# A change to a kernel

A Trainium2 kernel in Tile. Each change is traced through the code before it is run; then its result is given, and at the end why.

## The inputs

From the reference program:

~~~python
D_MODEL = 1024
BATCH = 1
SEQ = 256
DEPTH = 2
GRID_W = 64
CTX_LEN = 256
N_EVEN = (DEPTH + 1) // 2
N_ODD = DEPTH // 2
EPS = 1e-6
A_CH = D_MODEL // 2
CONV_K = 31
B_CH = D_MODEL // 2
B_HEADS = 8
B_HD = B_CH // B_HEADS
CHUNK = 128
IN_E = 2 * A_CH + 2 * B_CH
QK_NOPE = 128
QK_ROPE = 64
V_HD = 128
MLA_HEADS = D_MODEL // V_HD
Q_RANK = 384
KV_RANK = 256
IN_O = Q_RANK + KV_RANK + QK_ROPE
ROPE_AXIS = QK_ROPE // 2
ROPE_FREQS = ROPE_AXIS // 2
ROPE_BASE = 10000.0
Q_BLOCK = 128
ATTN_SCALE = (QK_NOPE + QK_ROPE) ** -0.5
D_FF = 2816
N_EXPERTS = 8
TOP_K = 2
D_EXPERT = 3584
DEPTH_2 = 1
HEAD_DIM = 64
ATTN_SCALE_2 = HEAD_DIM ** -0.5
SWA_HEADS = 8
SWA_KV_HEADS = 2
SWA_WINDOW = 128
SWA_Q = SWA_HEADS * HEAD_DIM
SWA_KV = SWA_KV_HEADS * HEAD_DIM
SSM_WIDTH = 512
SSM_GROUP = 16
SSM_GROUPS = SSM_WIDTH // SSM_GROUP
SSM_STATE = 64
DT_MIN = 0.001
DT_MAX = 0.1
MOBA_HEADS = 8
MOBA_KV_HEADS = 2
MOBA_BLOCK = 256
MOBA_TOPK = 3
MOBA_Q_CHUNK = 64
MOBA_Q = MOBA_HEADS * HEAD_DIM
def setup_inputs(seed=0):
    out = dict(first_inputs(seed))
    for name, value in second_inputs(seed + 1).items():
        if name != "x":
            out[name + "_2"] = value
    return out
def setup_inputs(seed=0):
    import zlib
    import numpy as np
    out = dict(_drawn_inputs(seed))
    spreads = {}
    factors = {'e_conv_b': 8.0,
     'e_ln_a_g': 7.093,
     'e_ln_a_b': 7.167,
     'e_ln_v_g': 8.0,
     'e_ln_v_b': 8.0,
     'e_b_s': 8.0,
     'o_g_q': 8.0,
     'o_g_kv': 8.0,
     'norm_mix_2': 5.911,
     'sinks_2': 77.425,
     'lam_re_2': 64.0,
     'lam_im_2': 37.52,
     'log_step_2': 39.384,
     'b_re_2': 52.28,
     'b_im_2': 53.024,
     'c_re_2': 52.872,
     'c_im_2': 51.68,
     'norm_ffn_2': 8.721,
     'norm_final_2': 22.541}
    for name, (base, spread) in spreads.items():
        noise = np.random.default_rng([zlib.crc32(name.encode()), seed]).standard_normal(out[name].shape)
        drawn = base * np.exp(spread * noise) if base else spread * noise
        out[name] = __import__('jax').numpy.asarray(drawn.astype(out[name].dtype))
    for name, factor in factors.items():
        out[name] = (out[name] * factor).astype(out[name].dtype)
    return out
~~~

## The kernel

This version passes the check below. Parts that the changes do not touch are left out, as marked.

~~~python
import math
from contextlib import ExitStack
from itertools import chain
import numpy as np
import concourse.bass as bass
import concourse.tile as tile
from concourse import mybir
from concourse.bass import ds
F32 = mybir.dt.float32
F32R = mybir.dt.float32r
I32 = mybir.dt.int32
AF = mybir.ActivationFunctionType
ALU = mybir.AluOpType
AX = mybir.AxisListType
ET = mybir.EngineType
# ... lines 16 to 21 left out
        self.at = {}
        self.parts = []
# ... lines 24 to 26 left out
        self.at[name] = (self.n, arr.shape[1])
# ... lines 28 to 38 left out
def pack(inp):
# ... lines 40 to 63 left out
    xs = np.stack([f["x"][0, :128], f["x"][0, 128:], f["ctx"][0, :128], f["ctx"][0, 128:]], axis=1)
# ... lines 65 to 79 left out
    out["eff13"] = np.stack([np.concatenate([blk(w1, slice(c * 128, c * 128 + 128)),
                                             blk(w3, slice(c * 128, c * 128 + 128))], axis=1) for c in range(22)])
    u = []
    for c0, c1 in FF_GROUPS:
        for d in range(2):
            for c in range(c0, c1, 2):
                u.append(blk(w2[c * 128:(c + 2) * 128], slice(d * 512, d * 512 + 512)))
# ... lines 87 to 91 left out
    for cs in (kv, np.arange(384)):
        for h in range(2):
            u.append(blk(w[h * 512:(h + 1) * 512], cs))
# ... lines 95 to 97 left out
    out["ouqn"] = np.stack([np.concatenate(nope[4 * i:4 * i + 4], axis=1) for i in range(2)])
    rp = []
    for c in range(4):
        for pm in (np.arange(64), perm):
            rp.append(blk(w, np.concatenate([2 * c * 192 + 128 + pm, (2 * c + 1) * 192 + 128 + pm])))
    out["ouqr"] = np.stack([np.concatenate(rp[4 * i:4 * i + 4], axis=1) for i in range(2)])
    w = f["o_w_ukv"][0]
    kc = [blk(w, slice(h * 256, h * 256 + 128)) for h in range(8)]
    vc = [blk(w, np.concatenate([np.arange(h * 256 + 128, h * 256 + 256) for h in range(4 * b, 4 * b + 4)]))
          for b in range(2)]
    out["oukv"] = np.stack([np.concatenate(vc, axis=1), np.concatenate(kc, axis=1)])
# ... lines 109 to 113 left out
    moe = np.empty((8, 42, 128, 2048), np.float32)
    for e in range(8):
        for b in range(7):
            cs = slice(b * 512, (b + 1) * 512)
            for z, w in enumerate((w1[e], w3[e])):
                for h in range(2):
                    moe[e, b * 4 + z * 2 + h] = blk(w[h * 512:(h + 1) * 512], cs)
        for u in range(14):
            moe[e, 28 + u] = blk(w2[e][u * 256:(u + 1) * 256])
    out["moe"] = moe
    r8 = np.arange(8, dtype=np.float32)
    tri = (r8[None, :] < r8[:, None]).astype(np.float32)
    out["cmoe"] = np.concatenate([
        np.broadcast_to(tri.reshape(1, 64), (128, 64)), np.broadcast_to(r8, (128, 8)),
# ... lines 128 to 134 stand in the diff
        z = np.zeros((2, 64, 16, 2, 16), np.float32)
        for g in range(2):
            z[g, :, :, g, :] = v[:, g].transpose(1, 0, 2)
        return z.reshape(128, 512)
    out["ssmp"] = np.stack([pad_states(f["b_re_2"][0]), pad_states(f["b_im_2"][0]),
                            pad_states(f["c_re_2"][0].transpose(0, 2, 1)),
                            pad_states(f["c_im_2"][0].transpose(0, 2, 1))], axis=1)
    w = f["w_in_2"][0]
    hd = lambda o, c: np.concatenate([np.arange(o + c * 64, o + c * 64 + 64),
                                      np.arange(o + (c + 4) * 64, o + (c + 4) * 64 + 64)])
    ch = [np.arange(768 + c * 128, 896 + c * 128) for c in range(4)]
    ch += [np.arange(512, 640)] + [hd(0, c) for c in range(4)]
    ch += [np.arange(1792, 1920)] + [hd(1280, c) for c in range(4)]
    out["w2in"] = np.stack([np.concatenate([blk(w, ch[2 * i]), blk(w, ch[2 * i + 1])], axis=1) for i in range(7)]
# ... lines 149 to 155 left out
    for d in range(4):
        u.append(np.concatenate([gch(0, 2 * d), gch(0, 2 * d + 1)], axis=1))
        u.append(np.concatenate([gch(2, 2 * d), gch(2, 2 * d + 1)], axis=1))
        u.append(np.concatenate(two(ws, d) + two(wm, d), axis=1))
    wg = f["w_glu_2"][0]
    for z in range(2):
        u.append(np.concatenate([blk(wg, slice(c * 128 + o, c * 128 + o + 128))
                                 for c in (2 * z, 2 * z + 1) for o in (0, 512)], axis=1))
    for d in range(4):
        u.append(np.concatenate([gch(1, 2 * d), gch(1, 2 * d + 1)], axis=1))
    for d in range(2):
        u.append(np.concatenate(two(wb, 2 * d) + two(wb, 2 * d + 1), axis=1))
    w = f["w_out_2"][0]
    for d in range(2):
        for h in range(2):
            u.append(blk(w[h * 512:(h + 1) * 512], slice(d * 512, d * 512 + 512)))
    out["w2mix"] = np.stack(u)
    w1, w2 = f["w_ff1_2"][0], f["w_ff2_2"][0]
    out["w2ff"] = np.stack([z for i in range(16) for z in (
        np.concatenate([blk(w1, slice(c * 128, c * 128 + 128)) for c in (2 * i, 2 * i + 1)], axis=1),
        blk(w2[i * 256:(i + 1) * 256]))])
    q = np.arange(128, dtype=np.float32)
    own = np.where(q[:, None] >= q[None, :], q[:, None] - q[None, :], np.float32(1e30))
    prev = q[:, None] - q[None, :] + 128
    win = np.where(prev < 128, prev, np.float32(1e30))
    out["dist"] = np.stack([np.concatenate([own, win, own], axis=1), np.concatenate([own, prev, own], axis=1)], axis=1)
    t = np.arange(256)
    pos = np.stack([t // 64, t % 64], axis=1).astype(np.float32)
    inv = (np.float32(10000.0) ** (-np.arange(16, dtype=np.float32) / np.float32(16))).astype(np.float32)
    ang = (pos[:, :, None, None] * inv) * np.ones((1, 1, 2, 1), np.float32)
    cs = np.cos(ang.astype(np.float32)).reshape(256, 64)
    sn = (np.sin(ang.astype(np.float32)) * np.array([-1.0, 1.0], np.float32)[None, None, :, None]).reshape(256, 64)
    out["ropen"] = np.stack([z.reshape(2, 128, 64).transpose(1, 0, 2) for z in (cs, sn)], axis=1)
    out["ropet"] = np.stack([np.concatenate([z.T, z.T], axis=0) for z in (cs, sn)], axis=1)
    return {k: np.ascontiguousarray(v, dtype=np.float32) for k, v in out.items()}
# ... lines 191 to 196 stand in the diff
class K:
    def __init__(self, nc, tc, a, es):
        self.nc, self.tc, self.a, self.es = nc, tc, a, es
        self.spare = None
        self.rings, self.turn = [], 0
    def pool(self, name, bufs=1, **kw):
        return self.es.enter_context(self.tc.tile_pool(name=name, bufs=bufs, **kw))
    def unit(self, src, n=2048):
        if self.spare is not None:
            raw = self.spare()
        else:
            pool, name = self.rings[self.turn % len(self.rings)]
            self.turn += 1
            raw = pool.tile([128, 2048], F32, name=name)
        self.nc.sync.dma_start(raw[:, :n], src)
        return raw
    def split(self, src, n):
        h = self.whl.tile([128, 1024], F32R, name="wh")
        l = self.whl.tile([128, 1024], F32R, name="wl")
        self.nc.scalar.copy(h[:, :n], src)
        self.nc.vector.tensor_sub(l[:, :n], src, h[:, :n].bitcast(F32))
        return h[:, :n], l[:, :n]
    def halves(self, src, n=1024):
        raw = self.unit(src, 2 * n)
        return [self.split(raw[:, h * n:(h + 1) * n], n) for h in range(2)]
    def mm3(self, ps, s, m, first, last):
        mm = self.nc.tensor.matmul
        mm(ps, s[0], m[0], start=first, stop=False)
        mm(ps, s[0], m[1], start=False, stop=False)
        mm(ps, s[1], m[0], start=False, stop=last)
    def rsqrt(self, v, n):
# ... lines 228 to 236 left out
        for _ in range(3):
# ... lines 238 to 255 left out
        for _ in range(3):
# ... lines 257 to 265 left out
    def four(self):
        return ([self.pO.tile([128, 512], F32, name="psO") for _ in range(2)]
                + [self.pA.tile([128, 512], F32, name="psA") for _ in range(2)])
# ... lines 269 to 273 left out
def run(gen, n=None):
    while n is None or n > 0:
        if next(gen, None) is None:
            return
        n = n and n - 1
def ada_part(k, l, i):
    nc, a = k.nc, k.a
    ps = k.pT.tile([128, 512], F32, name="psT")
    for kc in range(8):
        raw = k.unit(a["w_ada"][l, kc * 128:(kc + 1) * 128, i * 2048:(i + 1) * 2048])
# ... lines 284 to 288 left out
    for j in range(4):
        src = a["b_ada"][l, i * 2048 + j * 512:i * 2048 + (j + 1) * 512].unsqueeze(0)
# ... lines 291 to 293 left out
    pt = k.pT.tile([128, 512], F32, name="psT")
# ... lines 295 to 332 left out
        k.nc.vector.tensor_scalar(d, k.ident, rs, None, op0=ALU.mult)
        return d
def mod_T(k, sums, A, B, H, L, by_tile=True):
# ... lines 336 to 340 left out
    for g, d2 in order:
        sl = slice(g * 256, (g + 1) * 256)
        if g not in dg:
            dg[g] = [sums.diag(2 * g + t) for t in range(2)]
        ps = k.pA.tile([128, 512], F32, name="psA")
# ... lines 346 to 351 left out
        for z in range(2):
            d = 2 * d2 + z
            zs = slice(z * 256, (z + 1) * 256)
# ... lines 355 to 362 left out
def layer0_mixer(k):
# ... lines 364 to 374 left out
    w0 = k.halves(a["ein"][0])
# ... lines 376 to 390 left out
            ps = k.pA.tile([128, 512], F32, name="psA") if c else k.pO.tile([128, 512], F32, name="psO")
# ... lines 392 to 401 left out
    for b in (1, 0):
        pss = [k.pA.tile([128, 512], F32, name="psA") for _ in range(2)] + [
            (k.pA if b else k.pO).tile([128, 512], F32, name="psA" if b else "psO") for _ in range(2)]
        for h in range(2):
            raw = k.unit(a["ein"][4 + 2 * b + h])
            for q in range(2):
                w = k.split(raw[:, q * 1024:(q + 1) * 1024], 1024)
                for kk in range(2):
                    kc = h * 4 + q * 2 + kk
                    sl = slice(kk * 512, (kk + 1) * 512)
                    for t in range(4):
                        ts_ = slice(t * 128, (t + 1) * 128)
# ... lines 414 to 436 left out
    pcv = k.pA.tile([128, 512], F32, name="psA")
# ... lines 438 to 446 left out
        sl = slice(t, t + 256)
# ... lines 448 to 466 left out
    at = []
    for t in range(4):
        ps = (k.pO if t % 2 else k.pT).tile([128, 512], F32, name="psO" if t % 2 else "psT")
# ... lines 470 to 480 left out
        ps = k.pT.tile([128, 512], F32, name="psT")
# ... lines 482 to 484 left out
        nc.scalar.activation(s, ps, AF.Silu, scale=lg[:, c:c + 1], bias=lb[:, c:c + 1])
# ... lines 486 to 489 left out
        ps = k.pA.tile([128, 512], F32, name="psA")
# ... lines 491 to 495 left out
        ps = k.pA.tile([128, 512], F32, name="psA")
# ... lines 497 to 500 left out
    def out_part(d, h, pss, tmajor=False):
        raw = k.unit(a["ewout"][2 * d + h])
# ... lines 503 to 508 left out
        for q, kk, t in idx:
            kc = (1 - h) * 4 + q * 2 + kk
            sl = slice(kk * 512, (kk + 1) * 512)
            ts_ = slice(t * 128, (t + 1) * 128)
            k.mm3(pss[t], (catH[:, kc, ts_], catL[:, kc, ts_]), (ws[q][0][:, sl], ws[q][1][:, sl]),
                  h == 0 and q == 0 and kk == 0, h == 1 and q == 1 and kk == 1)
    pss0 = ([k.pO.tile([128, 512], F32, name="psO") for _ in range(2)]
            + [k.pA.tile([128, 512], F32, name="psA") for _ in range(2)])
# ... lines 517 to 520 left out
    pss1 = ([k.pA.tile([128, 512], F32, name="psA") for _ in range(2)]
            + [k.pO.tile([128, 512], F32, name="psO") for _ in range(2)])
# ... lines 523 to 532 left out
def residual(k, t, d, ps, g, sums=True):
    nc = k.nc
    m = k.tmp.tile([128, 512], F32, name="act", bufs=k.nact)
    sl = slice(d * 512, (d + 1) * 512)
# ... lines 537 to 540 left out
def layer0_ffn(k):
# ... lines 542 to 546 left out
    w0 = k.halves(a["eff13"][0])
# ... lines 548 to 555 left out
    for c0, c1 in FF_GROUPS:
        hid = {}
# ... lines 558 to 561 left out
                ps = k.pA.tile([128, 512], F32, name="psA")
# ... lines 563 to 570 left out
            hH = p.tile([128, 512], F32R, name="hidH")
            hL = p.tile([128, 512], F32R, name="hidL")
# ... lines 573 to 578 left out
        last = c1 == FF_GROUPS[-1][1]
        for d in range(2):
# ... lines 581 to 587 left out
            for c, cc, t in idx:
                if c not in ws:
                    raw = k.unit(a["eff2"][un + (c - c0) // 2], 1024)
# ... lines 591 to 595 left out
                ts_ = slice(t * 128, (t + 1) * 128)
# ... lines 597 to 604 left out
    k.nc.scalar.activation(H, ps, AF.Identity, scale=g)
    k.nc.vector.scalar_tensor_tensor(L, ps, g, H.bitcast(F32), op0=ALU.mult, op1=ALU.subtract)
def layer1_attention(k):
# ... lines 608 to 617 left out
    w0 = k.halves(a["owin"][0], 768)
# ... lines 619 to 622 left out
    def w_in(b, ntile, widths):
        pss = [k.pA.tile([128, 512], F32, name="psA") for _ in range(2)]
        if ntile == 4:
            pss += [k.pO.tile([128, 512], F32, name="psO") for _ in range(2)]
        for h in range(2):
            ws = k.halves(a["owin"][2 * b + h], 768) if b + h else w0
            run(ada, 1)
            for q, w in enumerate(ws):
                for kk in range(2):
                    kc = h * 4 + q * 2 + kk
                    for t in range(ntile):
                        sl = slice(kk * 384, kk * 384 + widths[t])
                        ts_ = slice(t * 128, (t + 1) * 128)
# ... lines 636 to 638 left out
    def latent(pss, width, g, name):
# ... lines 640 to 650 left out
        H = p.tile([128, nch, n * 128], F32R, name=name + "H", tag=tag, bufs=2)
        L = p.tile([128, nch, n * 128], F32R, name=name + "L", tag=tag, bufs=2)
        for c in range(nch):
            ps = k.pA.tile([128, 512], F32, name="psA")
# ... lines 655 to 672 left out
    raw = k.unit(a["oukv"][0])
    v = k.big.tile([128, 4, 1024], F32, name="xTH")
    for b in range(2):
        w = k.split(raw[:, b * 1024:(b + 1) * 1024], 1024)
        for t in range(4):
            ps = k.pA.tile([128, 512], F32, name="psA")
            for kc in range(2):
                sl = slice(kc * 512, (kc + 1) * 512)
                ts_ = slice(t * 128, (t + 1) * 128)
                k.mm3(ps, (kvT[0][:, kc, ts_], kvT[1][:, kc, ts_]), (w[0][:, sl], w[1][:, sl]), kc == 0, kc == 1)
            nc.scalar.copy(v[:, t, b * 512:(b + 1) * 512], ps)
    ps = k.pA.tile([128, 512], F32, name="psA")
# ... lines 685 to 688 left out
    raw = k.unit(a["oukv"][1])
# ... lines 690 to 693 left out
            ps = k.pA.tile([128, 512], F32, name="psA")
# ... lines 695 to 700 left out
    for u in range(2):
        raw = k.unit(a["ouqn"][u], 1536)
# ... lines 703 to 705 left out
                ps = k.pA.tile([128, 512], F32, name="psA")
# ... lines 707 to 711 left out
    for u in range(2):
        raw = k.unit(a["ouqr"][u], 1536)
        for b in range(2):
            w = k.split(raw[:, b * 768:(b + 1) * 768], 768)
            ps = k.pA.tile([128, 512], F32, name="psA")
# ... lines 717 to 725 left out
    for c in range(4):
        pts = [p.tile([128, 4, 256], F32, name="PT", bufs=2) for _ in range(2)]
        for qt in range(2):
            qs = slice(qt * 128, (qt + 1) * 128)
            S = [k.pA.tile([128, 512], F32, name="psA") for _ in range(2)]
            for z in range(2):
                nc.tensor.matmul(S[z], qT[:, 2 * c + z, qs], kT[:, 2 * c + z, :], start=True, stop=False)
            for z in range(2):
                zs = slice(z * 64, (z + 1) * 64)
                nc.tensor.matmul(S[z], qr[zs, c, qs], kpT[zs, :], start=False, stop=True)
            for z in range(2):
                P = softmax(k, S[z], ATT_SCALE)
                pt = k.pT.tile([128, 512], F32, name="psT")
# ... lines 739 to 741 left out
        for z in range(2):
            h = 2 * c + z
            po = k.pO.tile([128, 512], F32, name="psO")
# ... lines 745 to 760 left out
    pb = k.pO.tile([128, 512], F32, name="psO")
# ... lines 762 to 765 left out
    pl = [k.pO.tile([128, 512], F32, name="psO") for _ in range(2)]
    for d in range(2):
        pss = [k.pA.tile([128, 512], F32, name="psA") for _ in range(2)]
        for h in range(2):
            raw = k.unit(a["owo"][2 * d + h])
# ... lines 771 to 774 left out
            for q, kk, t in idx:
                kc = h * 4 + q * 2 + kk
                sl = slice(kk * 512, (kk + 1) * 512)
                ts_ = slice(t * 128, (t + 1) * 128)
# ... lines 779 to 798 left out
ALL_ENGINES = [ET.SP, ET.PE, ET.DVE, ET.Activation, ET.Pool]
def moe(k):
    nc, a = k.nc, k.a
    p = k.es.enter_context(k.tc.tile_pool(name="moe", bufs=1))
    cm = k.cm
    tri = cm[:, 0:64].rearrange("p (a b) -> p a b", a=8)
    r8 = cm[:, 64:72]
# ... lines 806 to 811 left out
    def order(v, lead, name):
# ... lines 813 to 816 left out
        b0, b1 = v.unsqueeze(n).to_broadcast(sh), v.unsqueeze(n + 1).to_broadcast(sh)
        nc.vector.tensor_tensor(big, b0, b1, op=ALU.is_gt)
        nc.vector.tensor_tensor(eq, b0, b1, op=ALU.is_equal)
        tr = tri if n == 1 else tri.unsqueeze(1).to_broadcast(sh)
# ... lines 821 to 823 left out
        nc.vector.tensor_reduce(rk, big, axis=AX.X, op=ALU.add)
# ... lines 825 to 829 left out
    ps = k.pA.tile([128, 512], F32, name="psA")
    for i, m in enumerate((U, ones)):
# ... lines 832 to 840 left out
    S0 = p.tile([128, 2, 256], F32R, name="S", bufs=2)
# ... lines 842 to 848 left out
    perm = p.tile([128, 8, 8], F32, name="perm")
    nc.vector.tensor_tensor(perm, er.unsqueeze(1).to_broadcast([128, 8, 8]), r8.unsqueeze(2).to_broadcast([128, 8, 8]),
                            op=ALU.is_equal)
    info = p.tile([128, 24], F32, name="info")
    w2 = p.tile([128, 8, 8], F32, name="permw")
    for i, v in enumerate((r8, pc[:, 2, :])):
        nc.vector.tensor_tensor(w2, perm, v.unsqueeze(1).to_broadcast([128, 8, 8]), op=ALU.mult)
        nc.vector.tensor_reduce(info[:, i * 8:(i + 1) * 8], w2, axis=AX.X, op=ALU.add)
    nc.vector.tensor_tensor(led, info[:, 8:16], caps, op=ALU.subtract)
    nc.vector.tensor_scalar(led, led, 0.0, None, op0=ALU.max)
    nc.vector.tensor_reduce(info[:, 16:17], led, axis=AX.X, op=ALU.max)
    infoi = p.tile([128, 24], I32, name="infoi")
# ... lines 861 to 867 stand in the diff
        return out
    posr = permuted(pc[:, 0:2, :], "posr")
    selr = permuted(sel, "selr")
    sel1 = p.tile(sh3, F32, name="sel1")
    sel2 = p.tile(sh3, F32, name="sel2")
    nc.vector.tensor_scalar(sel1, rk, 0.0, None, op0=ALU.is_equal)
    nc.vector.tensor_scalar(sel2, rk, 1.0, None, op0=ALU.is_equal)
    m1 = p.tile([128, 2], F32, name="m1")
    nc.vector.tensor_reduce(m1, lg, axis=AX.X, op=ALU.max)
    lw = p.tile(sh3, F32, name="lw")
    nc.vector.tensor_tensor(lw, lg, sel2, op=ALU.mult)
    m2 = p.tile([128, 2], F32, name="m2")
    nc.vector.tensor_reduce(m2, lw, axis=AX.X, op=ALU.add)
# ... lines 881 to 888 left out
    nc.vector.tensor_tensor(gt, sel1, g1.unsqueeze(2).to_broadcast(sh3), op=ALU.mult)
    nc.vector.tensor_tensor(lw, sel2, e2.unsqueeze(2).to_broadcast(sh3), op=ALU.mult)
    nc.vector.tensor_add(gt, gt, lw)
    gater = permuted(gt, "gater")
    def slots(r, base, out, n=128):
        for t in range(2):
            nc.vector.tensor_scalar(out[:, t, :], iota[:, base:base + n], posr[:, t, r:r + 1], selr[:, t, r:r + 1],
                                    op0=ALU.is_equal, op1=ALU.mult)
    def slots_T(S, name):
        pt = k.pA.tile([128, 512], F32, name="psA")
        for t in range(2):
            nc.tensor.transpose(pt[:, t * 128:(t + 1) * 128], S[:, t, :].bitcast(F32), k.ident)
# ... lines 901 to 923 stand in the diff
            nc.vector.tensor_sub(L[:, d:d + 4, :], src, H[:, d:d + 4, :].bitcast(F32))
        return H, L
    late = []
    def settle():
        while late:
            late.pop()()
    def expert(r, e, xe, ST, mode="add", extra=None):
        xH, xL = xe
        def src(u):
# ... lines 933 to 944 stand in the diff
                pss = []
                if extra is not None:
                    px = k.pA.tile([128, 512], F32, name="psA")
                for z in range(2):
                    ps = k.pA.tile([128, 512], F32, name="psA")
                    for h in range(2):
                        raw = k.unit(src(b * 4 + z * 2 + h))
                        for q in range(2):
                            w = k.split(raw[:, q * 1024:(q + 1) * 1024], 1024)
                            for kk in range(2):
                                kc = h * 4 + q * 2 + kk
                                sl = slice(kk * 512, (kk + 1) * 512)
                                k.mm3(ps, (xH[:, kc, :], xL[:, kc, :]), (w[0][:, sl], w[1][:, sl]), kc == 0, kc == 7)
                        if extra is not None:
                            for kc in range(4 * h, 4 * h + 4):
                                for j in range(4):
                                    o = (kc % 4) * 512 + j * 128
                                    nc.tensor.matmul(px[32 * j:32 * j + 32, z * 128:(z + 1) * 128], xex[:, kc, :],
                                                     raw[:, o:o + 128], start=(kc == 0), stop=(kc == 7))
                    pss.append(ps)
                s = k.tmp.tile([128, 512], F32, name="act", bufs=k.nact)
                nc.scalar.activation(s, pss[0], AF.Silu)
                m = k.tmp.tile([128, 512], F32, name="act2", tag="act", bufs=k.nact)
                nc.vector.tensor_mul(m, s, pss[1])
                if extra is not None:
                    sx = k.tmp.tile([128, 512], F32, name="actx", tag="act", bufs=k.nact)
                    nc.scalar.activation(sx[:, :128], px[:, 0:128], AF.Silu)
                    nc.vector.tensor_mul(sx[:, 128:256], sx[:, :128], px[:, 128:256])
            settle()
            if b > 0:
                for u in (2 * b - 2, 2 * b - 1):
                    raw = k.unit(src(28 + u))
                    for q in range(2):
                        c = u * 2 + q
                        w = k.split(raw[:, q * 1024:(q + 1) * 1024], 1024)
                        cs = slice((c % 4) * 128, (c % 4) * 128 + 128)
                        for d in range(2):
                            sl = slice(d * 512, (d + 1) * 512)
                            k.mm3(po[d], (hid[0][:, cs], hid[1][:, cs]), (w[0][:, sl], w[1][:, sl]), c == 0, c == 27)
                        if extra is not None:
                            for j in range(4):
                                nc.tensor.matmul(po[2][32 * j:32 * j + 32, 0:256], hid[2][:, 32 * (c % 4):32 * (c % 4) + 32],
                                                 raw[:, q * 1024 + j * 256:q * 1024 + (j + 1) * 256],
                                                 start=(c == 0), stop=(c == 27))
            if b < 7:
                pt = k.pA.tile([128, 512], F32, name="psA")
                for q in range(4):
                    nc.tensor.transpose(pt[:, q * 128:(q + 1) * 128], m[:, q * 128:(q + 1) * 128], k.ident)
                hH = p.tile([128, 512], F32R, name=tag + "H", bufs=2)
                hL = p.tile([128, 512], F32R, name=tag + "L", bufs=2)
                nc.scalar.copy(hH, pt)
                nc.vector.tensor_sub(hL, pt, hH.bitcast(F32))
                hid = [hH, hL]
                if extra is not None:
                    pt = k.pA.tile([128, 512], F32, name="psA")
                    nc.tensor.transpose(pt[:, :128], sx[:, 128:256], k.ident)
                    hx = p.tile([128, 128], F32, name="hxx", bufs=2)
                    nc.vector.tensor_copy(hx, pt[:, :128])
                    hid.append(hx)
                yield True
        oHL = []
        for d in range(2):
            oH = p.tile([128, 512], F32R, name="oH", tag=tag + "H", bufs=2)
            oL = p.tile([128, 512], F32R, name="oL", tag=tag + "L", bufs=2)
            o = po[d]
            if mode == "last":
                o = k.tmp.tile([128, 512], F32, name="og", tag="act", bufs=k.nact)
                nc.vector.tensor_mul(o, po[d], k.gate5[:, d * 512:(d + 1) * 512])
            nc.scalar.copy(oH, o)
            nc.vector.tensor_sub(oL, o, oH.bitcast(F32))
            oHL.append((oH, oL))
        if extra is not None:
            oxs = []
            for d in range(2):
                ox = k.tmp.tile([128, 512], F32, name="ox", tag="act", bufs=k.nact)
                nc.gpsimd.memset(ox, 0.0)
                for j in range(2 * d, 2 * d + 2):
                    js = slice(32 * j, 32 * j + 32)
                    nc.scalar.copy(ox[js, (j % 2) * 256:(j % 2) * 256 + 256], po[2][js, 0:256])
                oxs.append(ox)
        def scatter():
            for d in range(2):
                for t in range(2):
                    sl = slice(d * 512, (d + 1) * 512)
                    ps = k.pA.tile([128, 512], F32, name="psA")
                    ts_ = slice(t * 128, (t + 1) * 128)
                    nc.tensor.matmul(ps, ST[:, ts_], oHL[d][0], start=True, stop=False)
                    nc.tensor.matmul(ps, ST[:, ts_], oHL[d][1], start=False, stop=extra is None)
                    if extra is not None:
                        nc.tensor.matmul(ps, SxT[:, ts_], oxs[d], start=False, stop=True)
                    g = gater[:, t, r:r + 1]
                    if mode == "first":
                        nc.vector.tensor_scalar(k.y[:, t, sl], ps, g, None, op0=ALU.mult)
                    elif mode == "last":
                        nc.vector.scalar_tensor_tensor(k.Xx[:, t, sl], ps, g, k.Xx[:, t, sl], op0=ALU.mult, op1=ALU.add)
# ... lines 1040 to 1045 stand in the diff
        return nc.values_load(infoi[0:1, r:r + 1], engines=[ET.SP], min_val=0, max_val=7)
    def pair(r):
        S = new_S()
        for z in range(2):
# ... lines 1050 to 1068 stand in the diff
    for t in range(2):
# ... lines 1070 to 1097 stand in the diff
        n = 512 if z else 1024
        hl = []
        for part in "HL":
# ... lines 1101 to 1107 stand in the diff
        for j in range(0, n, 512):
            k.w0.append([x[:, j:j + 512] for x in hl])
    run(g)
    settle()
    norms = FinalNorms(k, p)
    norms.compute()
    def spare():
# ... lines 1115 to 1128 stand in the diff
    k.spare = None
    return norms.finish()
class FinalNorms:
    def __init__(self, k, p):
        self.k = k
        self.w = k.y
        self.ss = k.sm.tile([128, 8], F32, name="s12")
        self.dg = p.tile([128, 8, 32], F32, name="dg", tag="xex").rearrange("p a b -> p (a b)")
        self.v1 = [k.sm.tile([128, 1], F32, name="va") for _ in range(2)]
    def compute(self):
        k, nc = self.k, self.k.nc
        sv = self.ss.rearrange("p (s t d) -> p s t d", s=2, t=2)
        for d in range(2):
            sl = slice(d * 512, (d + 1) * 512)
            for s, x in enumerate((k.Xx, self.w)):
                for t in range(2):
                    if s:
                        nc.vector.tensor_mul(x[:, t, sl], k.Xx[:, t, sl], k.fg[:, sl])
                    j = k.tmp.tile([128, 512], F32, name="sq", tag="act", bufs=k.nact)
                    nc.scalar.activation(j, x[:, t, sl], AF.Square, accum_out=sv[:, s, t, d:d + 1])
        for t in range(2):
# ... lines 1150 to 1153 left out
            nc.vector.tensor_scalar(self.dg[:, t * 128:(t + 1) * 128], k.ident, k.inv_rms(v2, 1024), None, op0=ALU.mult)
    def finish(self):
        k = self.k
        for t in range(2):
            k.nc.vector.tensor_scalar(k.Xx[:, t, :], self.w[:, t, :], k.inv_rms(self.v1[t], 1024), None, op0=ALU.mult)
        return self.w, [self.dg[:, t * 128:(t + 1) * 128] for t in range(2)]
def softmax(k, S, scale):
    nc = k.nc
    mx = k.sm.tile([128, 1], F32, name="smx")
    nc.vector.reduce_max(mx, S, axis=AX.X)
    nm = k.sm.tile([128, 1], F32, name="snm")
    nc.vector.tensor_scalar(nm, mx, -scale, None, op0=ALU.mult)
    P = k.tmp.tile([128, 512], F32, name="P", tag="act", bufs=k.nact)
    sm = k.sm.tile([128, 1], F32, name="ssum")
    nc.scalar.activation(P, S, AF.Exp, scale=scale, bias=nm, accum_out=sm)
# ... lines 1169 to 1255 left out
        for _ in range(2):
            yield True
    for z, u in enumerate(us):
        ps = k.pA.tile([128, 512], F32, name="psA")
# ... lines 1260 to 1274 left out
def ssm_table(k, cw, i0, n):
    nc = k.nc
    t = [k.tmp.tile([128, 1024], F32, name=nm, tag="xn", bufs=k.nxn) for nm in ("tabC", "tabS", "tabm")]
    C, S, m0 = [v.rearrange("p (i t) -> p i t", i=n) for v in t]
# ... lines 1279 to 1296 left out
def ssm_scan(k, uT):
# ... lines 1298 to 1303 left out
    late = []
    def output():
        c, i, h, py = late.pop()
# ... lines 1307 to 1311 left out
    for c in range(4):
        py = k.pY.tile([128, 512], F32, name="psY")
        for i in range(4):
# ... lines 1315 to 1325 left out
            px = k.pX.tile([128, 512], F32, name="psX")
# ... lines 1327 to 1346 left out
def alibi_attention(k, q, kT, v, dist, h0, sinks, oH, oL):
    nc = k.nc
    for c in range(4):
        po = k.pO.tile([128, 512], F32, name="psO")
        Ss = [k.pS.tile([128, 512], F32, name="psS") for _ in range(2)]
        for qt in range(2):
            for z in range(2):
                zs = slice(z * 64, z * 64 + 64)
                o, n = (0, 128) if qt == 0 else (128, 256)
                nc.tensor.matmul(Ss[z][:, o:o + n], q[zs, c, qt * 128:(qt + 1) * 128], kT[zs, :n], start=True, stop=True)
        for z in range(2):
# ... lines 1358 to 1363 left out
            parts = (slice(0, 128), slice(128, 384))
# ... lines 1365 to 1382 left out
            pt = k.pS.tile([128, 512], F32, name="psS")
# ... lines 1384 to 1388 left out
            zs = slice(z * 64, z * 64 + 64)
# ... lines 1390 to 1394 left out
def second_block(k, W, dg, out):
# ... lines 1396 to 1398 left out
    hx = (xH, xL)
# ... lines 1400 to 1416 left out
    def fetch():
        src = next(seq, None)
# ... lines 1419 to 1427 left out
        for kc in range(n):
            w, sl = qs[kc // 4], slice(kc % 4 * 128, (kc % 4 + 1) * 128)
            k.mm3(ps, (w[0][:, sl], w[1][:, sl]), (m[0][:, kc, :], m[1][:, kc, :]), kc == 0, kc == n - 1)
    def pair(qs, m):
        ps = psG()
        n = len(qs) // 2
        for half in range(2):
            chunk(ps[:, half * 256:(half + 1) * 256], qs[half * n:(half + 1) * n], m)
        return ps
    with ExitStack() as es:
# ... lines 1438 to 1451 left out
        def values():
            ws = load()
            pss = [k.pO.tile([128, 512], F32, name="psO") for _ in range(2)]
            for kc in range(8):
                w = ws[kc // 4]
                sl = slice((kc % 4) * 256, (kc % 4 + 1) * 256)
                for t in range(2):
                    ts_ = slice(t * 128, (t + 1) * 128)
# ... lines 1460 to 1540 left out
        for d in range(2):
            pss = [(k.pS if d else k.pO).tile([128, 512], F32, name="psS" if d else "psO") for _ in range(2)]
            for h in range(2):
# ... lines 1544 to 1547 left out
                for q, kk, t in idx:
                    kc = h * 4 + q * 2 + kk
                    sl = slice(kk * 512, (kk + 1) * 512)
                    ts_ = slice(t * 128, (t + 1) * 128)
# ... lines 1552 to 1557 left out
    with ExitStack() as es:
        k.es = es
        p = k.pool("ff2", 6)
        po = [[k.pO.tile([128, 512], F32, name="psO") for _ in range(2)],
              [k.pS.tile([128, 512], F32, name="psS") for _ in range(2)]]
        hid = {}
        def ff1(u):
# ... lines 1565 to 1568 left out
            H = p.tile([128, 512], F32R, name="fH")
            L = p.tile([128, 512], F32R, name="fL")
# ... lines 1571 to 1573 left out
        def ff2(u):
            ws = load()
            H, L = hid.pop(u)
# ... lines 1577 to 1593 left out
        for t in range(2):
            rows = []
            for d in range(2):
# ... lines 1597 to 1599 left out
                rows.append(p.tile([128, 512], F32, name="row", tag="fH"))
# ... lines 1601 to 1606 left out
def build(nc, tc, a, o):
    with ExitStack() as es0:
# ... lines 1609 to 1613 left out
        k.wraw = k.pool("wraw", 5)
# ... lines 1615 to 1617 left out
        k.Xx = k.const.tile([128, 2, 1024], F32, name="Xx")
        k.cols = k.const.tile([128, a["cols"].shape[1]], F32, name="colst")
        k.ident = k.const.tile([128, 128], F32, name="identt")
# ... lines 1621 to 1651 left out
        with ExitStack() as es1:
# ... lines 1653 to 1659 left out
            extra = k.pool("wraw2", MOE_RING - 5)
# ... lines 1661 to 1688 left out
~~~

## The check

Each version is built for the chip and then run in the instruction-level simulator with its race detector on. The run must end, and the outputs must be finite and agree with the reference within bounds. A version can fail by a data race, a semaphore race, a deadlock, NaN or inf, wrong values, a read of memory that it has not written, or a refusal by the build. The simulator fills memory that was never written with NaN and refuses most reads of bytes that still belong to an earlier tile. Tile gives a tile its slot at its first write; tiles of one tag take their slots in the order in which the code first writes them, while other ready work may be reordered; a deadlock over slots is found when the kernel is built. The race detector takes semaphore waits and drains, with what follows from them, as order. Queue order serves between TensorE's matmuls and transposes, except in the row-tile case below; on another engine it does not order a compute instruction's write after an earlier compute instruction's read, whatever the distance. It also counts as data races, when nothing orders them, two engines on one PSUM bank and 32-partition quadrant, reads included; two matmuls from different row tiles of one tiling mode into one bank and quadrant; and two Pool instructions in which different Q7 cores both read or both write the same 16 partitions, the cores being counted from each operand's start partition. A wait on an engine's compute instruction covers its earlier compute instructions. Most reads of SBUF or PSUM bytes last written under another tensor's name are refused, padding included.

## Change 1, to the kernel above

~~~diff
--- before.py
+++ after.py
@@ -128,7 +128,7 @@
         np.triu(np.ones((128, 128), np.float32), 1), np.ones((128, 128), np.float32),
         np.broadcast_to(np.arange(288, dtype=np.float32), (128, 288)),
         np.broadcast_to((r8 == FIRST) * np.float32(1024), (128, 8)),
-        np.broadcast_to(np.where(r8 == 1, CAP1, 128).astype(np.float32), (128, 8))], axis=1)
+        np.broadcast_to(np.array([base_of(r) for r in range(8)], np.float32), (128, 8))], axis=1)
     out["rowf"] = np.stack([f["final_g"], f["norm_final_2"]])
     def pad_states(v):
         v = np.asarray(v, np.float32).reshape(16, 2, 64, 16)
@@ -191,6 +191,10 @@
 FIRST = 0
 MOE_RING = 6
 CAP1 = 160
+SMALL = (5, 6, 7)
+LAST = 7
+def base_of(r):
+    return CAP1 if r == 1 else 64 if r in SMALL else 128
 FF2_ORDER = [0, 2] + [u for i in range(2, 16) for u in (2 * i, 2 * i - 3)] + [29, 31]
 CONV_PE = 14
 FF_GROUPS = ((0, 8), (8, 16), (16, 22))
@@ -861,7 +865,7 @@
     nc.vector.tensor_copy(infoi[:, 0:17], info[:, 0:17])
     def permuted(v, name):
         out = p.tile(sh3, F32, name=name)
-        w = p.tile([128, 2, 8, 8], F32, name="permw2")
+        w = p.tile([128, 2, 8, 8], F32, name="permw2", tag="tke")
         nc.vector.tensor_tensor(w, v.unsqueeze(2).to_broadcast([128, 2, 8, 8]),
                                 perm.unsqueeze(1).to_broadcast([128, 2, 8, 8]), op=ALU.mult)
         nc.vector.tensor_reduce(out, w, axis=AX.X, op=ALU.add)
@@ -901,23 +905,26 @@
         ST = p.tile([128, 256], F32R, name=name, tag="ST", bufs=4)
         nc.scalar.copy(ST, pt[:, :256])
         return ST
-    def gather(S):
-        xf = p.tile([128, 8, 256], F32, name="xf")
+    def gather(S, n=256, name="xf"):
+        xf = p.tile([128, 8, 256], F32, name=name)[:, :, :n]
         for d2 in range(4):
             ps = k.pA.tile([128, 512], F32, name="psA")
             for z in range(2):
                 d = d2 * 2 + z
-                zs = slice(z * 256, (z + 1) * 256)
-                n = 0
+                zs = slice(z * n, (z + 1) * n)
+                i = 0
                 for x in (xnH, xnL):
                     for t in range(2):
-                        nc.tensor.matmul(ps[:, zs], x[:, t, d * 128:(d + 1) * 128], S[:, t, :], start=(n == 0), stop=(n == 3))
-                        n += 1
+                        nc.tensor.matmul(ps[:, zs], x[:, t, d * 128:(d + 1) * 128], S[:, t, :n], start=(i == 0), stop=(i == 3))
+                        i += 1
                 nc.scalar.activation(xf[:, d, :], ps[:, zs], AF.Identity, scale=A[:, d, 0:1], bias=B[:, d, 0:1])
         return xf
-    def parts(xf, z, name="xe", bufs=2):
-        H = p.tile([128, 8, 128], F32R, name=name + "H", bufs=bufs)
-        L = p.tile([128, 8, 128], F32R, name=name + "L", bufs=bufs)
+    def parts(xf, z, rest=False):
+        if rest:
+            HL = p.tile([128, 8, 256], F32R, name="xr", tag="xs")
+            H, L = HL[:, :, 0:128], HL[:, :, 128:256]
+        else:
+            H, L = [p.tile([128, 8, 128], F32R, name="xe" + part, bufs=2) for part in "HL"]
         for d in range(0, 8, 4):
             src = xf[:, d:d + 4, z * 128:(z + 1) * 128]
             nc.scalar.copy(H[:, d:d + 4, :], src)
@@ -933,12 +940,11 @@
             if isinstance(e, int):
                 return a["moe"][e, u]
             return a["moe"][ds(e, 1), u].rearrange("o p c -> (o p) c")
-        tag = "hx" if extra is not None else "hid"
+        tag = "hid"
         if extra is not None:
             xex, SxT = extra
-            po = [k.pX.tile([128, 512], F32, name="psX") for _ in range(3)]
-        else:
-            po = [k.pO.tile([128, 512], F32, name="psO") for _ in range(2)]
+        pool, name = (k.pO, "psO") if r == 0 else (k.pX, "psX")
+        po = [pool.tile([128, 512], F32, name=name) for _ in range(2 if extra is None else 3)]
         hid = None
         for b in range(8):
             if b < 7:
@@ -1040,6 +1046,67 @@
                     else:
                         nc.vector.scalar_tensor_tensor(k.y[:, t, sl], ps, g, k.y[:, t, sl], op0=ALU.mult, op1=ALU.add)
         late.append(scatter)
+    def small_expert(r, e, xf, i, Sd, mode="add"):
+        def src(u):
+            return a["moe"][ds(e, 1), u].rearrange("o p c -> (o p) c")
+        xs = slice(i * 64, (i + 1) * 64)
+        po = k.pO.tile([128, 512], F32, name="psO")
+        hid = None
+        for b in range(8):
+            if b < 7:
+                px = k.pA.tile([128, 512], F32, name="psA")
+                for z in range(2):
+                    for h in range(2):
+                        raw = k.unit(src(b * 4 + z * 2 + h))
+                        for kk in range(4):
+                            kc = 4 * h + kk
+                            for t in range(2):
+                                o = kk * 512 + t * 256
+                                nc.tensor.matmul(px[64 * t:64 * t + 64, z * 256:(z + 1) * 256], xf[:, kc, xs],
+                                                 raw[:, o:o + 256], start=(kc == 0), stop=(kc == 7))
+                m = k.tmp.tile([128, 512], F32, name="act", bufs=k.nact)
+                nc.scalar.activation(m[:, 0:256], px[:, 0:256], AF.Silu)
+                nc.vector.tensor_mul(m[:, 256:512], m[:, 0:256], px[:, 256:512])
+                settle()
+            if b > 0:
+                for u in (2 * b - 2, 2 * b - 1):
+                    raw = k.unit(src(28 + u))
+                    for q in range(2):
+                        c = u * 2 + q
+                        w = hid[:, (c % 2) * 128 + (c % 4) // 2 * 64:(c % 2) * 128 + (c % 4) // 2 * 64 + 64]
+                        for t in range(2):
+                            o = q * 1024 + t * 512
+                            nc.tensor.matmul(po[64 * t:64 * t + 64, :], w, raw[:, o:o + 512], start=(c == 0), stop=(c == 27))
+            if b < 7:
+                pt = k.pA.tile([128, 512], F32, name="psA")
+                for q in range(2):
+                    nc.tensor.transpose(pt[:, q * 128:(q + 1) * 128], m[:, 256 + q * 128:256 + (q + 1) * 128], k.ident)
+                hid = p.tile([128, 256], F32, name="hids", bufs=2)
+                nc.scalar.copy(hid, pt[:, :256])
+                yield True
+        settle()
+        o = po
+        if mode == "last":
+            o = k.tmp.tile([128, 512], F32, name="og", tag="act", bufs=k.nact)
+            for t in range(2):
+                ts_ = slice(64 * t, 64 * t + 64)
+                nc.vector.tensor_mul(o[ts_, :], po[ts_, :], k.gate5[ts_, t * 512:(t + 1) * 512])
+        oH = p.tile([128, 512], F32R, name="oH", tag="hidH", bufs=2)
+        oL = p.tile([128, 512], F32R, name="oL", tag="hidL", bufs=2)
+        nc.scalar.copy(oH, o)
+        nc.vector.tensor_sub(oL, o, oH.bitcast(F32))
+        def scatter():
+            for d in range(2):
+                for t in range(2):
+                    sl = slice(d * 512, (d + 1) * 512)
+                    ps = k.pA.tile([128, 512], F32, name="psA")
+                    ts_ = slice(d * 256 + t * 128, d * 256 + (t + 1) * 128)
+                    nc.tensor.matmul(ps, Sd[:, ts_], oH, start=True, stop=False)
+                    nc.tensor.matmul(ps, Sd[:, ts_], oL, start=False, stop=True)
+                    g = gater[:, t, r:r + 1]
+                    y = k.Xx if mode == "last" else k.y
+                    nc.vector.scalar_tensor_tensor(y[:, t, sl], ps, g, y[:, t, sl], op0=ALU.mult, op1=ALU.add)
+        late.append(scatter)
     def new_S():
         return p.tile([128, 2, 256], F32R, name="S", bufs=2)
     def index(r):
@@ -1050,19 +1117,35 @@
             slots(r + z, 0, S[:, :, z * 128:(z + 1) * 128])
         xf = gather(S)
         return [(xf, z, slots_T(S[:, :, z * 128:(z + 1) * 128], f"ST{r + z}")) for z in range(2)]
-    todo = {}
-    def ready(r):
-        if r not in todo:
-            todo.update(zip((r, r + 1), pair(r)))
-        xf, z, ST = todo[r]
-        return parts(xf, z), ST
+    def smalls():
+        S = new_S()
+        for i, r in enumerate(SMALL):
+            slots(r, 0, S[:, :, i * 64:(i + 1) * 64], 64)
+        xf = gather(S, 64 * len(SMALL), "xs")
+        out = []
+        for i in range(len(SMALL)):
+            Sd = p.tile([128, 2, 2, 64], F32R, name="Sd", tag="Sx")
+            for t in range(2):
+                nc.vector.tensor_copy(Sd[:, t], S[:, t, i * 64:(i + 1) * 64].bitcast(F32).unsqueeze(1).to_broadcast([128, 2, 64]))
+            pt = k.pA.tile([128, 512], F32, name="psA")
+            for t in range(2):
+                nc.tensor.transpose(pt[:, t * 128:(t + 1) * 128],
+                                    Sd[:, t].rearrange("p j s -> p (j s)").bitcast(F32), k.ident)
+            Z = p.tile([128, 512], F32R, name="Sz", tag="Sz" if SMALL[i] == LAST else "hxH",
+                       bufs=1 if SMALL[i] == LAST else 2)
+            nc.gpsimd.memset(Z.bitcast(F32), 0.0)
+            for d in range(2):
+                d_ = slice(64 * d, 64 * d + 64)
+                nc.scalar.copy(Z[d_, d * 256:(d + 1) * 256], pt[d_, :256])
+            out.append((xf, i, Z))
+        return out
     xe = parts(gather(S0), 0)
     g = expert(0, FIRST, xe, slots_T(S0[:, :, 0:128], "ST0"), "first")
-    run(g, 5)
+    run(g, 4)
     S = new_S()
     slots(1, 0, S, 256)
     xf = gather(S)
-    xe = parts(xf, 0, "xx", 1)
+    xe = parts(xf, 0)
     xex = p.tile([128, 8, 32], F32, name="xex")
     nc.vector.tensor_copy(xex, xf[:, :, 128:160])
     Sx = p.tile([128, 2, 4, 32], F32R, name="Sx")
@@ -1070,28 +1153,38 @@
         nc.vector.tensor_copy(Sx[:, t], S[:, t, 128:160].bitcast(F32).unsqueeze(1).to_broadcast([128, 4, 32]))
     SxT = slots_T(Sx.rearrange("p t j s -> p t (j s)"), "SxT")
     STx = slots_T(S[:, :, 0:128], "ST1")
-    gx = expert(1, index(1), xe, STx, "add", (xex, SxT.bitcast(F32)))
-    n = 0
-    for r in range(2, 8):
-        xe, ST = ready(r)
-        run(g)
-        g = expert(r, index(r), xe, ST, "last" if r == 7 else "add")
+    todo = {1: expert(1, index(1), xe, STx, "add", (xex, SxT.bitcast(F32)))}
+    run(g, 1)
+    for r, made in zip(SMALL, smalls()):
+        todo[r] = small_expert(r, index(r), *made, "last" if r == LAST else "add")
+    run(g)
+    pairs = {}
+    def start(r):
+        if r in (2, 3, 4):
+            if r not in pairs:
+                pairs.update(zip((r, r + 1), pair(r)))
+            xf, z, ST = pairs[r]
+            todo[r] = expert(r, index(r), parts(xf, z), ST)
+    for one, other in ((1, 5), (2, 6), (3, None), (4, 7)):
+        start(one)
         for b in range(7):
-            run(g, 1)
-            n += 1
-            if n % 5 == 3:
-                run(gx, 1)
-            if r == 7 and b == 0:
-                for t in range(2):
-                    nc.vector.tensor_mul(k.y[:, t, :], k.y[:, t, :], k.gate5)
-                    nc.vector.tensor_add(k.Xx[:, t, :], k.Xx[:, t, :], k.y[:, t, :])
-        if r == 5:
+            run(todo[one], 1)
+            if other is not None and (other != LAST or b > 1):
+                run(todo[other], 1)
+        if one == 3:
             k.gate5 = gate_rows(k, 1, 5, 0)
             k.fg = k.tmp.tile([128, 1024], F32, name="fgr", tag="xn", bufs=k.nxn)
             nc.gpsimd.dma_start(k.fg, a["rowf"][0:1, :].to_broadcast([128, 1024]))
-        if r == 6:
-            run(gx)
-            over = nc.values_load(infoi[0:1, 16:17], engines=ALL_ENGINES, min_val=0, max_val=256)
+        run(todo[one])
+        if other not in (None, LAST):
+            run(todo[other])
+    over = nc.values_load(infoi[0:1, 16:17], engines=ALL_ENGINES, min_val=0, max_val=256)
+    run(todo[LAST], 1)
+    for t in range(2):
+        nc.vector.tensor_mul(k.y[:, t, :], k.y[:, t, :], k.gate5)
+        nc.vector.tensor_add(k.Xx[:, t, :], k.Xx[:, t, :], k.y[:, t, :])
+    run(todo[LAST], 1)
+    g = todo[LAST]
     raw = k.unit(a["w2in"][0])
     k.w0 = []
     for z in range(3):
@@ -1101,7 +1194,7 @@
             if z:
                 hl.append(p.tile([128, 512], F32R, name="w0" + part, tag="hx" + part, bufs=2))
             else:
-                hl.append(p.tile([128, 8, 128], F32R, name="w0" + part, tag="xx" + part, bufs=1).rearrange("p d s -> p (d s)"))
+                hl.append(p.tile([128, 8, 128], F32R, name="w0" + part, tag="xe" + part, bufs=2).rearrange("p d s -> p (d s)"))
         o = (0, 1024, 1536)[z]
         nc.scalar.copy(hl[0], raw[:, o:o + n])
         nc.vector.tensor_sub(hl[1], raw[:, o:o + n], hl[0].bitcast(F32))
@@ -1115,14 +1208,14 @@
         return p.tile([128, 8, 256], F32, name="spare", tag="xf").rearrange("p a b -> p (a b)")
     k.spare = spare
     with k.tc.If(over > 0):
-        for r in range(4):
-            base = CAP1 if r == 1 else 128
+        for r in (0, 1, 2, 3) + SMALL:
+            base = base_of(r)
             cnt = nc.values_load(infoi[0:1, 8 + r:9 + r], engines=ALL_ENGINES, min_val=0, max_val=256)
             with k.tc.If(cnt > base):
                 S = new_S()
                 for z in range(2):
                     slots(r, base, S[:, :, z * 128:(z + 1) * 128])
-                xe = parts(gather(S), 0)
+                xe = parts(gather(S), 0, True)
                 run(expert(r, index(r), xe, slots_T(S[:, :, 0:128], f"STf{r}"), "last"))
                 settle()
         norms.compute()
~~~

### Trace

1. The diff, hunk by hunk.
 - `caps` in `cmoe` becomes `base_of(r)`: 128, 160, 128, 128, 128, 64, 64, 64.
 - New constants and `base_of`.
 - `permw2` moves to tag `tke`.
 - `gather` takes `n` and `name`; `parts` takes `rest`, which uses tag `xs`.
 - `expert` always uses tags `hidH`/`hidL`, with psO for r=0 and psX otherwise.
 - New `small_expert`: psA, one psO, `hids`, `hidH`/`hidL`.
 - New `smalls`: `S`, `xs`, `Sx`, `hxH`, `Sz`.
 - The schedule is rewritten, `w0` moves to `xe`, and the overflow loop covers ranks 0-3 and 5-7.

2. Capacities. Could the overflow pass miss tokens? It covers `base` to `base+127`, and both z halves use the same base. Rank 0 is the fixed expert; the others appear to be sorted by count (the sort lines are left out). 256 tokens × 2 give 512 picks, so rank 5 holds at most 512/5 = 102, under 64+128. Rank 4 holds at most 512/4 = 128, so its absence from the loop is covered. `led` compares with the new `caps`. Closed.

3. `gather(S, 192, "xs")`. Per ps, z=0 uses columns 0:192 and z=1 uses 192:384, inside 512 fp32. The z=0 group finishes (i=3) before z=1 starts, so clearing the bank's bits loses no sum. S columns 0:192 are written by three `slots` calls of 64. Columns 192:256 stay unwritten; `S[:, t, :n]` and `S[:, t, i * 64:(i + 1) * 64]` with i≤2 never reach them.

4. ff1 of `small_expert`. Stationary `xf[:, kc, xs]` is [128,64]. `raw[:, o:o+256]` with o = kk*512+t*256 gives px rows 64t+s, columns z*256+j, for channel t*256+j. Start is at kc=0, separately for t=0 (quadrants 0-1) and t=1 (quadrants 2-3). On trn2, the Trainium skill's PSUM page says `first_mm` clears the bank over only the quadrants written, so t=1 leaves t=0's bits alone. z=1 starts only after z=0's kc=7. These are column tiles of one 128-row tile, so TensorE queue order serves.

5. Hidden layout. Transpose q puts m columns 256+q*128.. into pt[channel, q*128+64t+s]. For c%4=3 the slice starts at 128+64: q=1, t=1, channel 256+128=384, which is chunk 3. For c%4=1 it starts at 128: q=1, t=0, channel 128. For c%4=2 it starts at 64: t=1, q=0, channel 256. All match `w2` row chunks. po rows 64t+s then hold output columns t*512+j; start at c=0 and stop at c=27 fall in separate quadrants.

6. Scatter. `Sd` duplicates the 64 slot columns, so pt rows 64d+s hold S transposed. Z gets rows 64d..64d+63 at columns d*256..; the rest is zero from the memset. `Sd[:, d*256+t*128..]` then selects only the d rows of oH, which are columns d*512+j. Unused halves multiply finite values by zero. Rank 7's `og` is written in both partition halves before `nc.scalar.copy(oH, o)`. Values agree.

7. Is `Z.bitcast(F32)` on Pool legal? It is SBUF, fp32, and under the same tensor name, so the zeros are written bytes when the matmul reads. ScalarE then overwrites two blocks, ordered by Tile. Whether the builder demands that each float32r operand be written as float32r, the Trainium skill does not say. This remains a residual risk.

8. Does the schedule deadlock on `hidH` (2 slots)? `run(g, 4)` then `run(g, 1)` advance expert 0, not expert 1, through block 4. `run(g)` ends it with both slots free for its two oH. Expert 1's block 0 calls `settle()` before its hH, so scatter 0 frees them.

9. First trip, (1,5). After seven steps each, expert 1 is at its seventh yield and rank 5 likewise; rank 5's state sits in `hids`, not `hidH`. `run(todo[1])` uses both slots for oH. `run(todo[5])` reaches block 7, calls `settle()` (scatter 1), and only then writes its oH. Expert 2's block 0 settles scatter 5 before its hH. (2,6) repeats this. No cycle over this tag.

10. Last trip, (4,7). Rank 7 runs at b=2..6, five blocks. Expert 4 finishes with its scatter pending. The next `run(todo[LAST], 1)` is block 5, whose `settle()` adds expert 4 into y. Only then is y multiplied by gate5 and added to Xx. The following step is block 6, and the later `run(g)` does block 7 and reads gate5, made during (3,None). 5+1+1 = 7 yields. `mode="last"` adds to Xx after `settle()`. The order of sums holds.

11. Other slots.
 - `ST` (4): ST0, SxT and ST1 first; ST2 and ST3 come after scatter 1; at `pair(4)` only ST3, ST4 and the unread ST5 are live.
 - `xf` (1): the pair-2 tile serves `parts` for 2 and 3 before `pair(4)` writes it.
 - `xe` (2): at most two experts are in overlap.
 - `Sx` (1): Sx, then three Sd in turn, each ending at its transposes.
 - `hxH` (2): Sz5 and Sz6, released by scatters before `w0` takes both.
 - psO: expert 0's two are read before rank 5's block 1 writes its own; the smalls' po follow one another.
 - psX: three for expert 1, then two each.

12. Overflow branch. `k.w0` now lives in `xe`, so would `parts` overwrite it? It passes `rest=True` and takes `xs`, whose rank 7 reads ended at block 6. `spare` takes `xf` after `parts` has read it. HL halves are both written for d=0 and d=4 before matmuls.

13. `permw2` on `tke`: the matching name is in omitted lines, apparently `order`'s scratch. 512 bytes per partition; each use ends at its reduce.

14. Registers: `index` for 1, 5, 6, 7 are held on SP together, and later one more. The limit is not stated.

15. Space: added `xs` 8192, `Sz` 2048, `hids` 2048; removed `xx` 2×4096 and `permw2` 512. Net growth is about 3584 bytes per partition; the total cannot be formed.

16. PSUM engines: px's ScalarE read and then the VectorE multiply are chained through m[:, 0:256]; po's ScalarE copy and then the VectorE subtract are chained through oH. No unordered pair.

17. Nothing found fails. The riskiest new access is the float32r matmul on Z, partly filled by a Pool memset through an fp32 view; the line `nc.gpsimd.memset(Z.bitcast(F32), 0.0)` closes the unwritten-read question, leaving a builder rule, the register limit and the space total unseen. Forecast: it should pass, with a refusal by the build as the main alternative.

Verdict before the run: it passes the check (chance of passing: 70 in 100).

### Result

The version passed the check. It also gave the right result on a Trainium2 chip.

## Why change 1 passed

A near version deadlocked:

~~~text
DeadlockException: Deadlock detected!
Tile raw_22743 (needed by I-22744, InstDMACopy from kernel.py::215) is waiting for a slot of tag 'raw' (without tag= or offset=, a tile's tag is its name) of pool 'wraw' (bufs=5); all of that tag's slots are held by raw_22285, raw_22345, raw_22432, raw_22518, raw_22602.
Tile xeH_14163 (needed by I-14097, BassTileConditionalBlock from kernel.py::1206) is waiting for a slot of tag 'xeH' (without tag= or offset=, a tile's tag is its name) of pool 'moe' (bufs=2); only 1 of that tag's slots is held (by w0H_13992), but this control-flow block can't start until as many are free as its body uses.
[cut]
~~~

From that version to this one:

~~~diff
--- before.py
+++ after.py
@@ -866,5 +866,5 @@
     def permuted(v, name):
         out = p.tile(sh3, F32, name=name)
-        w = p.tile([128, 2, 8, 8], F32, name="permw2")
+        w = p.tile([128, 2, 8, 8], F32, name="permw2", tag="tke")
         nc.vector.tensor_tensor(w, v.unsqueeze(2).to_broadcast([128, 2, 8, 8]),
                                 perm.unsqueeze(1).to_broadcast([128, 2, 8, 8]), op=ALU.mult)
@@ -907,5 +907,5 @@
         return ST
     def gather(S, n=256, name="xf"):
-        xf = p.tile([128, 8, n], F32, name=name)
+        xf = p.tile([128, 8, 256], F32, name=name)[:, :, :n]
         for d2 in range(4):
             ps = k.pA.tile([128, 512], F32, name="psA")
@@ -920,7 +920,10 @@
                 nc.scalar.activation(xf[:, d, :], ps[:, zs], AF.Identity, scale=A[:, d, 0:1], bias=B[:, d, 0:1])
         return xf
-    def parts(xf, z, name="xe", bufs=2):
-        H = p.tile([128, 8, 128], F32R, name=name + "H", bufs=bufs)
-        L = p.tile([128, 8, 128], F32R, name=name + "L", bufs=bufs)
+    def parts(xf, z, rest=False):
+        if rest:
+            HL = p.tile([128, 8, 256], F32R, name="xr", tag="xs")
+            H, L = HL[:, :, 0:128], HL[:, :, 128:256]
+        else:
+            H, L = [p.tile([128, 8, 128], F32R, name="xe" + part, bufs=2) for part in "HL"]
         for d in range(0, 8, 4):
             src = xf[:, d:d + 4, z * 128:(z + 1) * 128]
@@ -1065,5 +1068,5 @@
                 nc.scalar.activation(m[:, 0:256], px[:, 0:256], AF.Silu)
                 nc.vector.tensor_mul(m[:, 256:512], m[:, 0:256], px[:, 256:512])
-            settle()
+                settle()
             if b > 0:
                 for u in (2 * b - 2, 2 * b - 1):
@@ -1082,4 +1085,5 @@
                 nc.scalar.copy(hid, pt[:, :256])
                 yield True
+        settle()
         o = po
         if mode == "last":
@@ -1212,5 +1216,5 @@
                 for z in range(2):
                     slots(r, base, S[:, :, z * 128:(z + 1) * 128])
-                xe = parts(gather(S), 0)
+                xe = parts(gather(S), 0, True)
                 run(expert(r, index(r), xe, slots_T(S[:, :, 0:128], f"STf{r}"), "last"))
                 settle()
~~~

The easiest place to break was the overflow branch. `k.w0` now takes one of the two slots of `xeH` and one of `xeL` (`tag="xe" + part, bufs=2`, for z = 0 only), w0 is kept for the next block, and the conditional block after it calls `parts` again.

In the near version that call was `parts(gather(S), 0)`, and the body makes that call for seven ranks, so it used more `xeH` slots than the one left free. The message names it: `xeH_14163`, needed by a `BassTileConditionalBlock`, cannot start because a slot is held by `w0H_13992`, and a control-flow block waits until as many slots are free as its body uses. That rule comes from the message. The wait on `raw` is likely downstream of it; the message is cut.

Here `parts(gather(S), 0, True)` writes `HL` under `tag="xs"`, whose last readers, rank 7's ff1 matmuls, end before the branch. For the shared slot, `gather` now allocates `[128, 8, 256]` and slices it, the same size as `xr`.

The diff also moves `settle()` in `small_expert`: at b = 7 it now follows the last ff2 matmuls and still precedes `oH`. No message shown ties the deadlock to that move; its separate effect is not run.

The trace in hindsight. The forecast was right. Step 12 decided it: w0 lives in `xe`, so the branch takes `xs`. It asked about overwriting, though; the actual danger was a block waiting for held slots.

Step 12's "whose rank 7 reads ended at block 6" holds: ff1 runs only for b < 7. Step 9's "reaches block 7, calls `settle()` (scatter 1), and only then writes its oH" holds.

Step 11's "psX: three for expert 1, then two each" counts only the experts' tiles, and as such it stands.

Steps 2 (sorting), 13 and 15 rested on left-out lines or a guess. The result settles the doubts on `Z.bitcast(F32)`, the registers in step 14, and space.

To carry over. When tiles kept past a conditional block move onto another tag, check that the block's body uses no more slots of that tag for the tiles it first writes than stay free, since the block cannot start until as many slots are free as its body uses for those tiles.
